# A change to a kernel

A Trainium2 kernel in Tile. Each change is traced through the code before it is run; then its result is given, and at the end why.

## The inputs

From the reference program:

~~~python
D_MODEL = 1024
BATCH = 1
SEQ = 256
DEPTH = 1
GRID_W = 64
CTX_LEN = 256
EPS = 1e-6
ROPE_THETA = 10000.0
Q_BLOCK = 128
DIFF_HEADS = 4
DIFF_HEAD_DIM = 64
DIFF_V_DIM = 2 * DIFF_HEAD_DIM
DIFF_WIDTH = DIFF_HEADS * DIFF_V_DIM
DIFF_SCALE = DIFF_HEAD_DIM ** -0.5
MLA_HEADS = 4
MLA_NOPE = 128
MLA_ROPE = 64
MLA_V = 128
MLA_Q_RANK = 256
MLA_KV_RANK = 128
MLA_WIDTH = MLA_HEADS * MLA_V
MLA_SCALE = (MLA_NOPE + MLA_ROPE) ** -0.5
MIX_WIDTH = DIFF_WIDTH + MLA_WIDTH
ROPE_PAIRS = DIFF_HEAD_DIM // 4
IN_SPLITS = (DIFF_HEADS * 2 * DIFF_HEAD_DIM,
             DIFF_HEADS * 2 * DIFF_HEAD_DIM,
             DIFF_HEADS * DIFF_V_DIM,
             MLA_Q_RANK,
             MLA_KV_RANK,
             MLA_ROPE)
IN_COLS = sum(IN_SPLITS)
N_EXPERTS = 32
TOP_K = 4
D_FF = 1024
SWIGLU_LIMIT = 7.0
SWIGLU_ALPHA = 1.702
MOE_BLOCK = 128
POOL_WINDOWS = (2, 4, 8, 16)
POOL_GROUP = D_MODEL // 8
POOL_WIDTH = len(POOL_WINDOWS) * POOL_GROUP
DIL_HEADS_PER_GROUP = 4
S5_CH = 16
def setup_inputs(seed=0):
    out = dict(first_inputs(seed))
    for name, value in second_inputs(seed + 1).items():
        if name != "x":
            out[name + "_2"] = value
    return out
def setup_inputs(seed=0):
    import zlib
    import numpy as np
    out = dict(_drawn_inputs(seed))
    spreads = {}
    factors = {'attn_norm_w': 3.099,
     'q_norm_w': 8.0,
     'kv_norm_w': 8.0,
     'lambda_q1': 3.338,
     'lambda_q2': 200.0,
     'lambda_k2': 3.135,
     'subln_w': 3.532,
     'router_b': 10.663,
     'b1': 8.0,
     'b2': 8.0,
     'attn_norm_g_2': 4.152,
     'pool_scale_2': 6.681,
     's5_a_re_2': 64.0,
     's5_a_im_2': 31.4,
     's5_log_dt_2': 33.096,
     's5_b_re_2': 43.752,
     's5_b_im_2': 44.896,
     's5_c_re_2': 44.16,
     's5_c_im_2': 43.416,
     'ffn_norm_g_2': 13.331,
     'final_norm_g_2': 22.829,
     'rel_bias_2': 3.505}
    for name, (base, spread) in spreads.items():
        noise = np.random.default_rng([zlib.crc32(name.encode()), seed]).standard_normal(out[name].shape)
        drawn = base * np.exp(spread * noise) if base else spread * noise
        out[name] = jnp.asarray(drawn.astype(out[name].dtype))
    for name, factor in factors.items():
        out[name] = (out[name] * factor).astype(out[name].dtype)
    return out
~~~

## The kernel

This version passes the check below. Parts that the changes do not touch are left out, as marked.

~~~python
import math
from contextlib import ExitStack
import numpy as np
import concourse.bass as bass
import concourse.tile as tile
from concourse import mybir
F32 = mybir.dt.float32
F32R = mybir.dt.float32r
BF16 = mybir.dt.bfloat16
I32 = mybir.dt.int32
U32 = mybir.dt.uint32
AF = mybir.ActivationFunctionType
OP = mybir.AluOpType
AX = mybir.AxisListType
PSUM = bass.MemoryType.PSUM
DRAM = bass.MemoryType.DRAM
D = 1024
KB = 8
T = 256
EPS = 1e-6
LAM_INIT = 0.8 - 0.6 * math.exp(0.0)
N_EXP = 32
N_EARLY = 2
LAST = "GLGGBGBBB"
ADA = {8: (4,)}, (5, 6, 7, 8), (9, 10, 11)
MORE = ("q", "k0", "k1", "r", "b2", "b0", "b1", "v0", "v1")
# ... lines 27 to 36 stand in the diff
HID2 = 2816
SUB = 1024
C_ID, C_SEL, C_PERM, C_COS, C_SIN, C_PRE, C_P, C_SUF, C_NEG, C_MUL, C_IOTA, C_M4, C_M2, C_G2, C_BACK, C_INV, C_END = (
    int(z) for z in np.cumsum([0, 128, 2, 128, 256, 256, 128, 2, 128, 128, 128, 256, 4, 2, 2, 128, 1024]))
def shape_constants():
    f = np.float32
    c = np.zeros((128, C_END), f)
    i = np.arange(128)
    c[:, C_ID:C_SEL] = np.eye(128, dtype=f)
    c[:, C_SEL:C_PERM] = (i % 32)[:, None] == np.arange(2)[None, :]
    pos = i % 32
    partner = np.where(pos < 16, i + 16, i - 16)
    sign = np.where(pos < 16, -1.0, 1.0).astype(f)
    c[partner, C_PERM + i] = sign
    tok = np.arange(256)
    inv = (f(10000.0) ** (-np.arange(16, dtype=f) / f(16))).astype(f)
    axis = (i % 64) // 32
    place = np.where(axis[:, None] == 0, (tok // 64)[None, :], (tok % 64)[None, :]).astype(f)
    ang = (place * inv[i % 16][:, None]).astype(f)
    c[:, C_COS:C_SIN] = np.cos(ang)
    c[:, C_SIN:C_PRE] = np.sin(ang) * np.where(i % 32 < 16, f(-1.0), f(1.0))[:, None]
    c[:, C_PRE:C_P] = (i[:, None] < i[None, :]).astype(f)
    c[:, C_P:C_SUF] = i[:, None] + np.array([[0, 128]])
    c[:, C_SUF:C_NEG] = -(i[:, None] >= i[None, :]).astype(f)
    c[:, C_NEG:C_MUL] = np.where(i[:, None] < i[None, :], 0.0, -1e30).astype(f)
    c[:, C_MUL:C_IOTA] = (i[:, None] < i[None, :]).astype(f)
    c[:, C_IOTA:C_M4] = tok[None, :]
    c[:, C_M4:C_M2] = (i // 32)[:, None] == np.arange(4)[None, :]
    c[:, C_M2:C_G2] = (i // 64)[:, None] == np.arange(2)[None, :]
    c[:, C_G2:C_BACK] = (i // 16 % 2)[:, None] == np.arange(2)[None, :]
    c[:, C_BACK:C_INV] = np.eye(128, dtype=f)[::-1]
    for g, w in enumerate((2, 4, 8, 16)):
        c[:, C_INV + g * 256:C_INV + g * 256 + 256] = f(1.0) / np.minimum(tok + 1, w).astype(f)[None, :]
    j = np.arange(384)
    dist = 255 - j
    dd = np.clip(dist, 0, None)
    df = np.maximum(dd, 1).astype(f)
    large = 16 + (np.log(df / f(16)) / f(math.log(2048 / 16)) * f(16)).astype(np.int32)
    bucket = np.where(dd < 16, dd, np.minimum(large, 31))
    hot = np.zeros((32, 384), f)
    hot[bucket, j] = 1.0
    mask = np.zeros((12, 384), f)
    for h in range(12):
        ok = dist >= 0
        if h < 4:
            ok = ok & (dist <= 128)
        else:
            ok = ok & (dist % (4 if h < 8 else 16) == 0)
        mask[h] = np.where(ok, 0.0, -1e30)
    return c, hot, mask
class Chunk:
    def __init__(self, pieces, nk, nc_, more=False):
        self.pieces, self.nk, self.nc, self.more = pieces, nk, nc_, more
        self.tile, self.left = None, 0
class Place:
    def __init__(self, make, more=False, once=False):
        self.make, self.more, self.once, self.chunk = make, more, once, None
class Ring:
    def __init__(self, parts):
        self.parts = parts
    def __call__(self):
        self.parts = self.parts[1:] + self.parts[:1]
        return self.parts[-1]
class Stream:
    def __init__(self, K, raw, plan, look):
        self.K, self.look = K, look
        self.plan, self.item = iter(plan), None
        self.ahead, self.ready, self.last = [], [], None
        self.raws = [Place(lambda dt=F32: raw.tile([128, 2 * SUB], dt, name="raw", tag="raw")) for _ in range(4)]
        self.split, self.apart, self.kept, self.held = None, [], [], []
        self.use([])
    def use(self, others, first=True):
        self.places = others + self.raws if first else self.raws + others
    def add(self, others):
        self.places = others + self.places
    def load(self, n=99):
        nc = self.K.nc
        for _ in range(n):
            item = self.item or next(self.plan, None)
            self.item = item
# ... lines 117 to 132 left out
            while item is not None and item[0] is ch:
# ... lines 134 to 169 left out
    def get(self, hold=False):
# ... lines 171 to 173 left out
        while len(self.ready) < self.look + 1 and self.emit():
# ... lines 175 to 187 left out
    def free(self):
        while self.kept:
# ... lines 190 to 205 left out
class Kern:
# ... lines 207 to 270 left out
    def run(self, upto=9):
        tc, nc = self.tc, self.nc
        with ExitStack() as st:
            self.const = st.enter_context(tc.tile_pool(name="const", bufs=1, reuse_waits="tile"))
            self.keep = st.enter_context(tc.tile_pool(name="keep", bufs=2, reuse_waits="tile"))
# ... lines 276 to 279 left out
            with tc.tile_pool(name="early", bufs=1, side="right", reuse_waits="tile") as self.early, \
                    tc.tile_pool(name="big", bufs=1, side="right", reuse_waits="tile") as self.big:
# ... lines 282 to 288 left out
    def weights(self, upto):
# ... lines 290 to 292 left out
        if upto > 2:
            while not self.past:
# ... lines 295 to 378 left out
    def block1(self):
        tc, nc, A = self.tc, self.nc, self.A
        with ExitStack() as st:
# ... lines 382 to 386 left out
            self.xaT = self.keep.tile([128, KB, T], F32, name="xaT", tag="xT")
# ... lines 388 to 398 left out
            def drain(gens):
                gens = list(gens)
                while gens:
# ... lines 402 to 533 left out
    def prep_x(self):
# ... lines 535 to 538 left out
        self.xT = self.keep.tile([128, KB, T], F32, name="xT", tag="xT")
# ... lines 540 to 936 left out
    def moe(self):
        tc = self.tc
        with ExitStack() as st:
# ... lines 940 to 946 left out
            with tc.tile_pool(name="ps2a", bufs=1, space=PSUM, side="right", reuse_waits="tile") as pt:
# ... lines 948 to 951 left out
    def plan_moe(self):
        self.order = [0, 1] + [None] * (N_EXP - 2)
        for g in GROUPS:
            for p in g:
                while self.order[p] is None:
# ... lines 957 to 1008 left out
    def order_experts(self, ps, wa):
# ... lines 1010 to 1092 left out
        if SLIM < N_EXP:
            nc.vector.memset(self.room[:, SLIM:], 32.0)
# ... lines 1095 to 1152 left out
    def hidden_start(self, h, pick, n, q0=0):
# ... lines 1154 to 1158 left out
        else:
            sel = [pick[:, q0 + i:q0 + i + 1].to_broadcast([128, 128]) for i in range(len(h))]
# ... lines 1161 to 1163 left out
    def hidden_add(self, out, x, w, last, q0=0):
        w = w.rearrange("p (g q f) -> p g q f", g=2, q=4)
        for q, p in enumerate(out):
            self.nc.tensor.matmul(p, x, w[:, :, q0 + q, :], start=False, stop=last, skip_group_check=True)
    def turn_act(self, ps, v, at, q0, n):
# ... lines 1169 to 1174 left out
        nc.vector.tensor_copy(at[:, 2 * q0:2 * q0 + 2 * m, :].rearrange("p (a i) s -> p i a s", a=m),
                              p.rearrange("p i (a s) -> p i a s", a=m))
    def out_banks(self, ps, n):
        py = [ps.tile([128, 512 if n > 32 else 256], F32, name="py", tag="m", bufs=2) for _ in range(2 if n == 128 else 1)]
# ... lines 1179 to 1196 left out
                ys.append([y])
            else:
                y = self.m.tile([128, 2, 512], F32R, name="yw", tag="P", bufs=2) if o == 0 else None
                ys.append([y[:, i, :] for i in range(2)] if o == 0 else
                          [self.m.tile([128, 512], F32R, name="yh", tag=f"yh{i}", bufs=1) for i in range(2)])
                hi, lo, p, g = *ys[-1], py[o], inf[:, 0:1]
            self.marks = (nc.scalar.activation(hi, p, AF.Copy, scale=g),
                          nc.vector.scalar_tensor_tensor(out=lo, in0=p, scalar=g, in1=hi.bitcast(F32), op0=OP.mult,
                                                         op1=OP.subtract))
        return ys
    def combine(self, acc, ys, back, n):
        kw = dict(start=False, stop=False, skip_group_check=True)
        if n == 32:
            for j in range(2):
                for y in ys:
                    for a in range(4):
                        r = slice(32 * a, 32 * a + 32)
                        self.nc.tensor.matmul(acc[:, 2 * a + j, :], y[r, j * 128:j * 128 + 128], back[r, :], **kw)
            return
        for b in range(KB):
            cs = slice(b % 4 * 128, b % 4 * 128 + 128)
            for y in ys[b // 4]:
                self.nc.tensor.matmul(acc[:, b, :], y[:, cs], back, **kw)
    def slots(self, ranks, n, place):
        P = self.m.tile([128, 2, len(ranks), 128], F32, name="P", tag="P", bufs=2)
        src = self.iotas[n]
        for i, rank in enumerate(ranks):
            for t in range(2):
                self.mark = self.nc.vector.tensor_scalar(out=P[:, t, i, :], in0=src, scalar1=rank[:, t, :], scalar2=None,
                                                         op0=OP.is_equal).ins
        return P, Place(lambda: self.place(f"b{3 + place}", [128, len(ranks), KB, n], F32))
    def experts(self, S, ps, pa, wa, first):
        tc, nc, A, wk = self.tc, self.nc, self.A, self.m
        groups = GROUPS
        size = [128 if g[0] in WIDE else 32 if g[0] >= SLIM else 64 for g in groups]
        seq = [q for g in groups for q in g]
        P, xe = {}, {}
        tasks = []
        def later(subs, fn, *args):
            tasks.append([subs, fn, args])
        aside, beat = iter(()), 0
        def tick():
            nonlocal beat
            beat += 1
            for t in list(tasks):
                t[0] -= 1
                if t[0] <= 0:
                    tasks.remove(t)
                    t[1](*t[2])
            if beat % 2 == 0:
                next(aside, None)
        def know(j):
            if j < len(seq):
                z = seq[j]
                self.order[z] = nc.values_load(self.which[:, z:z + 1], engines=(mybir.EngineType.SP,),
                                               min_val=0, max_val=N_EXP - 1)
        xe[0] = first
        order = self.order_experts(ps, self.wa)
        with tc.issue_after(self.mark.ins):
            self.hidden_bias(self.biases[0])
        self.acc = acc = pa.tile([128, KB, T], F32, name="acc")
        def biases():
            for b in range(KB):
                nc.tensor.matmul(acc[:, b, :], self.biases[1][:, b * 128:(b + 1) * 128], self.GT, start=(b % 2 == 0), stop=False,
                                 skip_group_check=True)
        j = 0
        for g, places in enumerate(groups):
            more = g + 1 < len(groups)
            n = size[g]
            nb = next(z for z in (4, 2) if z * len(groups[g + 1]) * size[g + 1] <= 512) if more else 0
            todo = list(range(0, KB, nb)) if more else []
            for i, q in enumerate(places):
                if j:
                    know(j + 2)
                if i == 0 and g == 2:
                    with tc.issue_after(self.mark):
                        self.load_mix()
                if i == 0 and g == 4:
                    aside = self.mix_first(ps)
                x = xe[g][:, i]
                at = wk.tile([128, KB, n], F32, name="at", tag="at", bufs=1)
                pick = self.pick[:, :, q] if g else self.pick0[:, :, q]
                keep = len(todo) * (len(places) - 1 - i) // len(places)
                def gathers(keep):
                    if len(todo) > keep:
                        if isinstance(xe[g + 1], Place):
                            xe[g + 1] = xe[g + 1].make()
                        self.gather(ps, P[g + 1], xe[g + 1], todo.pop(0), nb, size[g + 1], len(groups[g + 1]))
                ws = []
                for q0 in ((0, 2) if n == 128 else (0,)):
                    h, out = self.hidden_banks(ps, n)
                    self.hidden_start(h, pick, n, q0)
                    for k in range(KB):
                        if q0 == 0:
                            ws.append(S.get(n == 128))
                        self.hidden_add(out, x[:, k, :], ws[k][:, 0, :], k == KB - 1, q0)
                        if q0:
                            S.release()
                        tick()
                        if j == 0:
                            if next(order, "end") == "end":
                                order = iter((0,) * 99)
                                wa.close()
                                know(2)
                            continue
                        if q0 == 0 and k == 2:
                            inf, back = self.slot_info(ps, P[g][:, :, i, :], lambda t: self.GI[:, t, q, :])
                            if i == 0 and more:
                                P[g + 1], xe[g + 1] = self.slots([self.rank[:, :, z:z + 1] for z in groups[g + 1]],
                                                                 size[g + 1], (g + 1) % 2)
                        elif q0 or k > 3:
                            if n == 128 or k % 2:
                                gathers(keep)
                    vs = [(self.act_chunk(z), q0 + y * (128 // n)) for y, z in enumerate(h)]
                    if j:
                        gathers(keep)
                    for v, y in vs:
                        if q0 + 2 == 2 and n == 128:
                            later(3, self.turn_act, ps, v, at, y, n)
                        else:
                            self.turn_act(ps, v, at, y, n)
                if j == 0:
                    P[0], _ = self.slots([self.rank[:, :, z:z + 1] for z in groups[0]], 64, 0)
                    inf, back = self.slot_info(ps, P[g][:, :, i, :], lambda t: self.GI[:, t, q, :])
                    P[1], xe[1] = self.slots([self.rank[:, :, z:z + 1] for z in groups[1]], size[1], 1)
                    biases()
                    S.add([Place(lambda: self.place("c", [128, 2 * SUB], F32))])
                py, out = self.out_banks(ps, n)
                for s in range(4):
                    w = S.get()
                    for k in range(2):
                        kk = 2 * s + k
                        self.out_add(out, at[:, kk, :], w[:, k, :], kk)
                    tick()
                later(2, self.combine, acc, self.scaled(py, inf, n), back, n)
                j += 1
        while tasks:
            tick()
        for _ in aside:
            pass
        self.past = True
        S.use([])
        S.load(1)
        with self.after(self.marks):
            S.set_apart(2)
        self.overflow(ps)
    def overflow(self, ps):
        tc, nc, wk = self.tc, self.nc, self.m
        most = nc.values_load(self.most, min_val=0, max_val=T)
        with tc.If(most > 0):
            nc.vector.memset(self.turn_no, 0.0)
            with tc.For_i(0, 2 * N_EXP, 1) as _:
                one = wk.tile([128, N_EXP], F32, name="one", tag="sg", bufs=2)
                low = wk.tile([128, N_EXP], F32, name="one2", tag="sg", bufs=2)
                nc.vector.tensor_scalar(out=one, in0=self.place2, scalar1=self.turn_no, scalar2=None, op0=OP.is_equal)
                nc.vector.tensor_scalar(out=low, in0=self.place2, scalar1=1.0, scalar2=self.turn_no, op0=OP.add, op1=OP.is_equal)
                f = wk.tile([128, 16], F32, name="ovf", tag="ovf")
                junk = wk.tile([128, N_EXP], F32, name="junk", tag="v", bufs=2)
                def take(src, out):
                    nc.vector.scalar_tensor_tensor(out=junk[:src.shape[0]], in0=src, scalar=1.0, in1=one[:src.shape[0]],
                                                   op0=OP.mult, op1=OP.mult, accum_out=out)
                nc.vector.tensor_reduce(out=f[:, 0:1], in_=low, axis=AX.X, op=OP.add)
                nc.vector.tensor_tensor(out=one, in0=one, in1=low, op=OP.add)
                take(self.which_f, f[0:1, 1:2])
                take(self.over_f, f[0:1, 2:3])
                nc.vector.scalar_tensor_tensor(out=f[0:1, 3:4], in0=f[0:1, 0:1], scalar=-128.0, in1=f[0:1, 2:3],
                                               op0=OP.mult, op1=OP.add)
                nc.vector.tensor_scalar(out=f[0:1, 3:4], in0=f[0:1, 3:4], scalar1=0.0, scalar2=None, op0=OP.max)
                ints = wk.tile([1, 2], I32, name="ints", tag="ints")
                nc.vector.tensor_copy(ints[:, 0:1], f[0:1, 1:2])
                nc.vector.tensor_copy(ints[:, 1:2], f[0:1, 3:4])
                here = nc.values_load(ints[:, 1:2], min_val=0, max_val=T)
                with tc.If(here > 0):
                    e = nc.values_load(ints[:, 0:1], engines=(mybir.EngineType.SP,), min_val=0, max_val=N_EXP - 1)
                    self.rest(ps, e, f, take)
                nc.vector.tensor_scalar(out=self.turn_no, in0=self.turn_no, scalar1=1.0, scalar2=None, op0=OP.add)
    def rest(self, ps, e, f, take):
        nc, wk = self.nc, self.m
        P = wk.tile([128, 2, 1, 128], F32, name="P", tag="P", bufs=2)
        gi = wk.tile([128, 2, 2], F32, name="gi", tag="gi")
        pk = wk.tile([128, 4], F32R, name="pk", tag="pk")
        take(self.room, f[:, 1:2])
        nc.vector.scalar_tensor_tensor(out=f[:, 1:2], in0=f[:, 0:1], scalar=128.0, in1=f[:, 1:2], op0=OP.mult, op1=OP.add)
        for t in range(2):
            take(self.rank[:, t, :], f[:, 4 + t:5 + t])
            nc.vector.tensor_tensor(out=f[:, 4 + t:5 + t], in0=f[:, 4 + t:5 + t], in1=f[:, 1:2], op=OP.subtract)
            nc.vector.tensor_scalar(out=P[:, t, 0, :], in0=self.iota[:, :128], scalar1=f[:, 4 + t:5 + t], scalar2=None,
                                    op0=OP.is_equal)
            take(self.GI[:, t, :, 0], gi[:, t, 0:1])
            nc.vector.tensor_copy(gi[:, t, 1:2], self.GI[:, t, 0, 1:2])
        for q in range(4):
            take(self.pick[:, q, :].bitcast(F32), f[:, 6 + q:7 + q])
            nc.vector.tensor_copy(pk[:, q:q + 1], f[:, 6 + q:7 + q])
        n = 128
        plan = [z[0] for z in self.expert_plan(e)]
        def weights(i):
            ch = plan[i]
            w = self.place("k0", [128, 2048], F32).rearrange("p (k f) -> p k f", k=ch.nk)
            for _, src in ch.pieces:
# ... lines 1396 to 1402 left out
        for q0 in (0, 2):
            h, out = self.hidden_banks(ps, n)
            self.hidden_start(h, pk, n, q0)
            for k in range(KB):
                self.hidden_add(out, xe[:, 0, k, :], weights(k)[:, 0, :], k == KB - 1, q0)
            for a in range(2):
                self.turn_act(ps, self.act_chunk(h[a]), at, q0 + a, n)
        py, out = self.out_banks(ps, n)
# ... lines 1411 to 1421 left out
    def block2(self):
        tc, nc, A = self.tc, self.nc, self.A
        with ExitStack() as st:
# ... lines 1425 to 1428 left out
            with tc.tile_pool(name="mix3", bufs=1, reuse_waits="tile") as wk:
                self.xp = xp
                with tc.tile_pool(name="ps2c", bufs=1, space=PSUM, reuse_waits="tile") as ps:
                    self.b2 = (wk, ps)
                    u5 = self.norm_first(S)
                with tc.tile_pool(name="ps3", bufs=1, space=PSUM, reuse_waits="tile") as ps:
# ... lines 1435 to 1440 left out
            with tc.tile_pool(name="ffn3", bufs=1, reuse_waits="tile") as wk, tc.tile_pool(name="ps4", bufs=1, space=PSUM, reuse_waits="tile") as ps:
# ... lines 1442 to 1522 left out
    def norm_first(self, S):
        nc = self.nc
        wk, ps = self.b2
        self.x1T = x = self.keep.tile([128, KB, T], F32, name="x1T", tag="xT")
# ... lines 1527 to 1634 left out
    def mix(self, S, bg, u5):
# ... lines 1636 to 1689 left out
        while 2 not in self.ys:
            next(att)
        self.xbT = self.keep.tile([128, KB, T], F32, name="xbT", tag="xT")
# ... lines 1693 to 1702 left out
        merged = self.keep.tile([128, KB, T], F32, name="merged", tag="xT")
        for i, b in enumerate((0, 2, 1, 3)):
# ... lines 1705 to 1707 left out
            for z in LAST if b == 3 else "G" * 4 + "B" * nk:
                if z == "L":
                    while s5 in bg:
# ... lines 1711 to 1713 left out
                if z == "B":
                    while b not in self.ys:
# ... lines 1716 to 1773 left out
        h0 = self.keep.tile([128, 2, 2 * N_EARLY, T], F32R, name="h0", tag="xT")
# ... lines 1775 to 1802 left out
    def attend(self):
        yield from self.pool_mix()
        yield from self.stick()
        while self.go < 3:
# ... lines 1807 to 1858 left out
    def stick(self):
# ... lines 1860 to 1867 left out
        for h in range(4):
            while self.go < 1 + h // 2:
# ... lines 1870 to 1893 left out
            while self.sv is None:
# ... lines 1895 to 2092 left out
    def s5(self, u):
# ... lines 2094 to 2162 left out
        while self.done < 1:
# ... lines 2164 to 2262 left out
~~~

## The check

Each version is built for the chip and then run in the instruction-level simulator with its race detector on. The run must end, and the outputs must be finite and agree with the reference within bounds. A version can fail by a data race, a semaphore race, a deadlock, NaN or inf, wrong values, a read of memory that it has not written, or a refusal by the build. The simulator fills memory that was never written with NaN and refuses most reads of bytes that still belong to an earlier tile. Tile gives a tile its slot at its first write; tiles of one tag take their slots in the order in which the code first writes them, while other ready work may be reordered; a deadlock over slots is found when the kernel is built.

## Change 1, to the kernel above

~~~diff
--- before.py
+++ after.py
@@ -27,10 +27,10 @@
 S5X = 20, 3
 NX = 1
 WIDE = (2, 3, 4)
-SLIM = 17
+SLIM = N_EXP
 _MID = [list(range(p, min(p + 4, SLIM))) for p in range(5, SLIM, 4)]
 _SLIM = [list(range(p, min(p + 4, N_EXP))) for p in range(SLIM, N_EXP, 4)]
-GROUPS = [[0, 1], _SLIM[0], [2], _SLIM[1], [3], _SLIM[2], [4]] + _MID + _SLIM[3:]
+GROUPS = [[0, 1], _MID[0], [2], _MID[1], [3], _MID[2], [4]] + _MID[3:] + _SLIM
 LIMIT = 7.0
 ALPHA = 1.702
 SIG_LIMIT = 1.0 / (1.0 + math.exp(-ALPHA * LIMIT))
~~~

### Trace

1. The diff has one hunk in the constants.
 - `SLIM` goes from 17 to 32. It feeds `_MID`, `_SLIM`, `size` in `experts`, and the test before `nc.vector.memset(self.room[:, SLIM:], 32.0)`.
 - `GROUPS` now draws its early four-expert groups from `_MID`. It touches the tiles at `b3`/`b4`, tag `P`, the gather PSUM widths and the lists `todo`, `seq` and `order`.

2. Values. `range(5, 32, 4)` gives 5, 9, 13, 17, 21, 25, 29, so `_MID` has seven lists, the last being [29, 30, 31]. `_SLIM` is empty. `GROUPS` becomes [0,1], [5..8], [2], [9..12], [3], [13..16], [4], [17..20], [21..24], [25..28], [29..31]. Each of the places 0 to 31 appears once, and there are 11 groups as before. `size` is 64, 64, 128, 64, 128, 64, 128, 64, 64, 64, 64.

3. Is the skipped memset a lost write? With `SLIM` at 32 the slice `room[:, 32:]` would be empty, and `if SLIM < N_EXP:` skips it. In the old version this line overrode columns 17 to 31 only. The base fill of `room` is in left-out lines, so its value for those columns is not shown.

4. Do the larger tiles fit? `slots` asks `b4` for [128, 4, 8, 64] F32, which is 4*8*64*4 = 8192 bytes per partition. The old g = 7 ([5..8], odd, size 64) asked the same name for the same 8192 bytes. Even groups of 128 slots need 1*8*128*4 = 4096 bytes, and the old g = 8 already used 8192 on `b3`. Tag `P` has [128, 2, 4, 128], independent of `size`. No new maximum appears.

5. Is the gather width legal? `nb` is the first z of (4, 2) with z * len * size <= 512. For four experts of 64: 4*4*64 = 1024 fails and 2*4*64 = 512 fits, one 2 KiB bank. For [29..31]: 4*3*64 = 768 fails, 2*3*64 = 384 fits. For a single 128: 4*128 = 512, so `nb` = 4. The `next` always finds a value.

6. The number of gathers therefore changes. `todo = list(range(0, KB, nb))` has four entries for a following 64-slot group, [0, 2, 4, 6], where a 32-slot group needed only [0, 4]. Do enough calls to `gathers` exist in every group?

7. First trip, g = 0, n = 64, next size 64, `todo` = [0, 2, 4, 6].
 - i = 0, j = 0: inside the k loop the `if j == 0:` branch ends in `continue`, and after it `if j:` is false. No gather runs. `P[1], xe[1]` are made after the hidden part.
 - i = 1, j = 1: `keep` = 4 * 0 // 2 = 0. At k = 2 `slot_info` runs. `elif q0 or k > 3` with `if n == 128 or k % 2` admits k = 5 and k = 7 only. These pop 0 and 2. The later `if j: gathers(keep)` pops 4.
 - `q0` takes only the value 0 for n = 64, so there is no second round. Three pops against four entries leave [6].

8. Does another line drain the leftover? `gathers` pops at most one entry per call, and all its printed calls are those two places. At g = 1 the name `todo` is rebound to a fresh list for group 2, so entry 6 is dropped. Blocks 6 and 7 of `xe[1]` have no writer.

9. Is that part read? At g = 1, `x = xe[g][:, i]`, and the loop `for k in range(KB)` calls `self.hidden_add(out, x[:, k, :], ...)` with k = 6 and 7, for all four experts of [5..8]. The matmul reads SBUF bytes that this tile never received, either never written or left by an earlier user of the place. In the old version `todo` was [0, 4], emptied by k = 5 and k = 7, so this could not occur.

10. Middle trips. g = 2, 4, 6 have n = 128 and one place: k = 4, 5, 6, 7 give four calls in the first pass, after `xe` was made at k = 2. Four entries are emptied. g = 1, 3, 5 fill a 128-slot group with two entries over four places: enough.

11. Late trips. g = 7, 8, 9 have four places and four entries. i = 0: keep = 4*3//4 = 3, one pop; i = 1: keep = 3*2//4 = 1, two pops; i = 2: keep = 1*1//4 = 0, one pop. All are emptied. g = 10 has `more` false.

12. Expert loading: `know(2)` loads seq[2] = 5 and `know(j + 2)` follows `seq`; `plan_moe` walks the same `GROUPS`. The two stay in step.

13. Weighing: the missing gather at g = 0 is certain and independent of scheduling. It is met when the first expert of group 1 reads block 6 of `xe[1]`. NaN or wrong values would only be consequences of that read. The forecast is a read of unwritten or foreign bytes.

Verdict before the run: it reads memory that it has not written, or goes out of bounds (chance of passing: 4 in 100).

### Result

The version read memory that it had not written, or went out of bounds.

~~~text
RuntimeError: Attempt to read data for sbuf tensor at_b4_2770 (id: 329) accessed memory that's potentially conflicting with
  - at_b4_2471 (line 461, 
~~~

## Trying a fix

Step 8 found this fault. `at_b4_2770` fits `xe[1]`, which `slots` places at `b4`; blocks 6 and 7 likely still hold the bytes of `at_b4_2471`. The message is cut after "line 461". The repair must empty `todo` down to `keep` before `g` advances.

~~~diff
--- before.py
+++ after.py
@@ -1309,5 +1309,5 @@
                                 gathers(keep)
                     vs = [(self.act_chunk(z), q0 + y * (128 // n)) for y, z in enumerate(h)]
-                    if j:
+                    while j and len(todo) > keep:
                         gathers(keep)
                     for v, y in vs:
~~~

At j = 1 `keep` is 0, so after k = 5 and k = 7 the loop pops 4 and 6, and all eight blocks of `xe[1]` are written. At j = 0 it does not run; every later trip has already reached `keep`, so its order stays. Two gathers now stand back to back, which needs their PSUM tiles to be freed in turn. The unseen base fill of `room` and the earlier 8192-byte use of `b4` are the remaining risks, and both look modest. Chance of passing: 85 in 100.

The patched version passed the check.

The pass confirms that draining `todo` to `keep` before `g` advances is enough in the simulator; the patched version was not run on a chip. It cures the fault and leaves the change whole. At j = 1 the gathers of 4 and 6 stand back to back, with no expert matmul between them. The body of `gather` is left out; that a call at b fills blocks b to b + `nb` - 1 is read from the step of `todo`, and the pass agrees with it. The test `if n == 128 or k % 2` is another place where a fourth call could be admitted.

## Why change 1 failed

A tile's block must be written for that tile before a matmul reads it; the stated check refuses bytes that still belong to an earlier tile. Before the change, two deferred gathers met three calls at g = 0, so the list was emptied with one call to spare. After it four gathers met the same three calls, and the entry for blocks 6 and 7 was dropped. A chip would be harmed too (not run): by the code, each expert of group 1 would contract input blocks 6 and 7 with stale data.

The trace in hindsight. Steps 7 to 9 decided it, and the try leaned on step 8. Recounts agree: 11 groups, the last [29, 30, 31]; 8192 bytes for four experts of 64; four calls from the k loop in the first pass of each 128-slot group; pops of 1, 2 and 1 in groups 7 to 9. Step 3 left the base fill of `room` open because its lines are left out. The patched version passed with the changed `SLIM` and `GROUPS`, so that doubt, the space question of step 4 and the order question of step 12 are settled for the simulator on the inputs of the check. No second fault showed.

To carry over. When a change of group size or order alters how many pieces a list of deferred writes holds, count for each group, the first above all, how many calls can pop from it, including trips skipped by `continue`, and compare that with its length before the tile is read.
